# Transposing the x input through staged DMA moves and Vector 32×32 transposes instead of TensorE transposes

A Trainium2 kernel in raw Bass, reviewed for correctness before it was run.

## The reference

~~~python
import jax, jax.numpy as jnp
from jax import lax
import numpy as np
D_MODEL = 2048
BATCH = 1
SEQ = 256
DEPTH = 1
CHUNK = 64
Q_BLOCK = 128
MEM_LEN = 256
EPS = 1e-6
CONV_WIDTH = 1024
SHORT_CONV_K = 3
DIFF_HEADS = 8
DIFF_QK_DIM = 64
DIFF_V_DIM = 2 * DIFF_QK_DIM
DIFF_QK_WIDTH = DIFF_HEADS * 2 * DIFF_QK_DIM
DIFF_WIDTH = DIFF_HEADS * DIFF_V_DIM
CROSS_HEADS = 4
CROSS_HEAD_DIM = 256
CROSS_WIDTH = CROSS_HEADS * CROSS_HEAD_DIM
N_BRANCH = 3
D_FF = 5632
FFN_CONV_K = 3
IN_SPLITS = (CONV_WIDTH, CONV_WIDTH, CONV_WIDTH, DIFF_QK_WIDTH, DIFF_QK_WIDTH, DIFF_WIDTH, CROSS_WIDTH)
IN_WIDTH = sum(IN_SPLITS)
IN_OFFSETS = tuple(int(o) for o in np.cumsum(IN_SPLITS)[:-1])
kernel_name = "hybrid_gated_conv_diffattn_memxattn_block"
def rmsnorm(x, g):
    xf = x.astype(jnp.float32)
    y = xf * lax.rsqrt(jnp.mean(xf * xf, axis=-1, keepdims=True) + EPS)
    return (y * g.astype(jnp.float32)).astype(x.dtype)
def causal_dwconv(u, w):
    k = w.shape[0]
    return lax.conv_general_dilated(
        u, w[:, None, :].astype(u.dtype), window_strides=(1,), padding=[(k - 1, 0)],
        dimension_numbers=("NWC", "WIO", "NWC"), feature_group_count=u.shape[-1])
def short_conv_mixer(b, c, v, conv_w):
    return b * causal_dwconv(c * v, conv_w)
def diff_attention(q, k, v, lq1, lk1, lq2, lk2, g_sub, lambda_init):
    bsz, seq = q.shape[0], q.shape[1]
    n_blocks = seq // Q_BLOCK
    lam = (jnp.exp(jnp.sum(lq1.astype(jnp.float32) * lk1.astype(jnp.float32)))
           - jnp.exp(jnp.sum(lq2.astype(jnp.float32) * lk2.astype(jnp.float32)))
           + lambda_init)
    qh = q.transpose(0, 2, 3, 1, 4)
    kh = k.transpose(0, 2, 3, 1, 4)
    vh = v.transpose(0, 2, 1, 3)
    q_blocks = jnp.moveaxis(
        qh.reshape(bsz, DIFF_HEADS, 2, n_blocks, Q_BLOCK, DIFF_QK_DIM), 3, 0)
    key_chunk = jnp.arange(seq, dtype=jnp.int32) // CHUNK
    scale = DIFF_QK_DIM ** -0.5
    def block(args):
        qb, start = args
        s = jnp.einsum("bhcqd,bhckd->bhcqk", qb, kh,
                       preferred_element_type=jnp.float32) * scale
        q_chunk = (start + jnp.arange(Q_BLOCK, dtype=jnp.int32)) // CHUNK
        mask = key_chunk[None, :] <= q_chunk[:, None]
        p = jax.nn.softmax(jnp.where(mask, s, -jnp.inf), axis=-1)
        a = p[:, :, 0] - lam * p[:, :, 1]
        return jnp.einsum("bhqk,bhkd->bhqd", a.astype(vh.dtype), vh)
    starts = jnp.arange(n_blocks, dtype=jnp.int32) * Q_BLOCK
    o = lax.map(block, (q_blocks, starts))
    o = o.transpose(1, 0, 3, 2, 4).reshape(bsz, seq, DIFF_HEADS, DIFF_V_DIM)
    o = rmsnorm(o, g_sub) * (1.0 - lambda_init)
    return o.reshape(bsz, seq, DIFF_WIDTH)
def memory_cross_attention(q, mem_n, w_kv):
    bsz, seq = q.shape[0], q.shape[1]
    kv = mem_n @ w_kv
    k, v = jnp.split(kv, 2, axis=-1)
    k = k.reshape(bsz, -1, CROSS_HEADS, CROSS_HEAD_DIM)
    v = v.reshape(bsz, -1, CROSS_HEADS, CROSS_HEAD_DIM)
    s = jnp.einsum("bqhd,bkhd->bhqk", q, k, preferred_element_type=jnp.float32) * CROSS_HEAD_DIM ** -0.5
    p = jax.nn.softmax(s, axis=-1)
    o = jnp.einsum("bhqk,bkhd->bqhd", p.astype(v.dtype), v)
    return o.reshape(bsz, seq, CROSS_WIDTH)
def setup_inputs(seed: int = 0) -> dict:
    key = jax.random.key(seed)
    ks = jax.random.split(key, 26)
    def nrm(k, shape, scale):
        return jax.random.normal(k, shape, jnp.float32) * scale
    def gain(k, shape):
        return 1.0 + 0.05 * jax.random.normal(k, shape, jnp.float32)
    L, D = DEPTH, D_MODEL
    return {
        "x": nrm(ks[0], (BATCH, SEQ, D), 1.0),
        "mem": nrm(ks[1], (BATCH, MEM_LEN, D), 1.0),
        "g_mix_pre": gain(ks[2], (L, D)),
        "w_in": nrm(ks[3], (L, D, IN_WIDTH), D ** -0.5),
        "w_gate": nrm(ks[4], (L, D, N_BRANCH * D), D ** -0.5),
        "b_gate": nrm(ks[5], (L, N_BRANCH * D), 0.02),
        "conv_w": nrm(ks[6], (L, SHORT_CONV_K, CONV_WIDTH), SHORT_CONV_K ** -0.5),
        "w_conv_out": nrm(ks[7], (L, CONV_WIDTH, D), CONV_WIDTH ** -0.5),
        "lambda_q1": nrm(ks[8], (L, DIFF_QK_DIM), 0.1),
        "lambda_k1": nrm(ks[9], (L, DIFF_QK_DIM), 0.1),
        "lambda_q2": nrm(ks[10], (L, DIFF_QK_DIM), 0.1),
        "lambda_k2": nrm(ks[11], (L, DIFF_QK_DIM), 0.1),
        "g_diff_sub": gain(ks[12], (L, DIFF_V_DIM)),
        "w_diff_out": nrm(ks[13], (L, DIFF_WIDTH, D), DIFF_WIDTH ** -0.5),
        "g_mem": gain(ks[14], (L, D)),
        "w_mem_kv": nrm(ks[15], (L, D, 2 * CROSS_WIDTH), D ** -0.5),
        "w_cross_out": nrm(ks[16], (L, CROSS_WIDTH, D), CROSS_WIDTH ** -0.5),
        "w_o": nrm(ks[17], (L, D, D), D ** -0.5),
        "g_mix_post": gain(ks[18], (L, D)),
        "g_ffn_pre": gain(ks[19], (L, D)),
        "w_up": nrm(ks[20], (L, D, 2 * D_FF), D ** -0.5),
        "ffn_conv_w": nrm(ks[21], (L, FFN_CONV_K, 2 * D_FF), FFN_CONV_K ** -0.5),
        "w_down": nrm(ks[22], (L, D_FF, D), D_FF ** -0.5),
        "g_ffn_post": gain(ks[23], (L, D)),
    }
def reference(x, mem, g_mix_pre, w_in, w_gate, b_gate, conv_w, w_conv_out,
              lambda_q1, lambda_k1, lambda_q2, lambda_k2, g_diff_sub, w_diff_out,
              g_mem, w_mem_kv, w_cross_out, w_o, g_mix_post,
              g_ffn_pre, w_up, ffn_conv_w, w_down, g_ffn_post):
    bsz, seq = x.shape[0], x.shape[1]
    for l in range(DEPTH):
        lambda_init = 0.8 - 0.6 * float(np.exp(-0.3 * l))
        h = rmsnorm(x, g_mix_pre[l])
        proj = h @ w_in[l]
        cb, cc, cv, dq, dk, dv, xq = jnp.split(proj, IN_OFFSETS, axis=-1)
        y_conv = short_conv_mixer(cb, cc, cv, conv_w[l]) @ w_conv_out[l]
        y_diff = diff_attention(
            dq.reshape(bsz, seq, DIFF_HEADS, 2, DIFF_QK_DIM),
            dk.reshape(bsz, seq, DIFF_HEADS, 2, DIFF_QK_DIM),
            dv.reshape(bsz, seq, DIFF_HEADS, DIFF_V_DIM),
            lambda_q1[l], lambda_k1[l], lambda_q2[l], lambda_k2[l],
            g_diff_sub[l], lambda_init) @ w_diff_out[l]
        y_cross = memory_cross_attention(
            xq.reshape(bsz, seq, CROSS_HEADS, CROSS_HEAD_DIM),
            rmsnorm(mem, g_mem[l]), w_mem_kv[l]) @ w_cross_out[l]
        gates = jax.nn.sigmoid(h @ w_gate[l] + b_gate[l])
        g_a, g_b, g_c = jnp.split(gates, N_BRANCH, axis=-1)
        merged = g_a * y_conv + g_b * y_diff + g_c * y_cross
        x = x + rmsnorm(merged @ w_o[l], g_mix_post[l])
        h = rmsnorm(x, g_ffn_pre[l])
        u = causal_dwconv(h @ w_up[l], ffn_conv_w[l])
        gate, val = jnp.split(u, 2, axis=-1)
        x = x + rmsnorm((jax.nn.silu(gate) * val) @ w_down[l], g_ffn_post[l])
    return x
_drawn_inputs = setup_inputs
def setup_inputs(seed=0):
    import zlib
    import numpy as np
    out = dict(_drawn_inputs(seed))
    spreads = {}
    factors = {'b_gate': 8.0, 'lambda_k1': 8.0, 'lambda_q2': 8.0, 'g_mem': 8.0}
    for name, (base, spread) in spreads.items():
        noise = np.random.default_rng([zlib.crc32(name.encode()), seed]).standard_normal(out[name].shape)
        drawn = base * np.exp(spread * noise) if base else spread * noise
        out[name] = __import__('jax').numpy.asarray(drawn.astype(out[name].dtype))
    for name, factor in factors.items():
        out[name] = (out[name] * factor).astype(out[name].dtype)
    return out
~~~

## The kernel before

This version passed the check below.

Parts that the change does not touch are left out, as marked.

~~~python
from contextlib import ExitStack
import concourse.bass as bass
from concourse import mybir
F32 = mybir.dt.float32
F32R = mybir.dt.float32r
ALU = mybir.AluOpType
ACT = mybir.ActivationFunctionType
AX = mybir.AxisListType
P = 128
NT = 2
TOK = NT * P
CW = 512
BPC = CW // P
KB = 2
RING = 4
EPS = 1e-6
LAMBDA_INIT = 0.8 - 0.6 * 1.0
AHEAD = 1
MID = [(0, 0), (0, 1), (0, 2), (0, 3), (1, 0), (1, 1), (1, 2), (1, 3)]
SQ = 32
WARM = 6
def build_block_kernel(nc, x, mem, g_mix_pre, w_in, w_gate, b_gate, conv_w, w_conv_out,
# ... lines 23 to 25 left out
    D = x.shape[2]
    CONV = conv_w.shape[2]
    FF = w_down.shape[1]
    CROSS = w_cross_out.shape[1]
    DIFF = w_diff_out.shape[1]
    DH, DQK = 8, 64
    CH, CHD = 4, CROSS // 4
    DK = D // P
    HK = CONV // P
    FK = FF // P
    NCH = D // CW
    NUP = FF // CW
    GATE_OF = (0, 2, 1)
    assert x.shape[1] == TOK and mem.shape[1] == TOK and DIFF == DH * P and CONV == DIFF == CROSS
    in_cols = {"cb": 0, "cc": CONV, "cv": 2 * CONV, "dq": 3 * CONV, "dk": 4 * CONV, "dv": 5 * CONV, "xq": 6 * CONV}
    proj = [("mv", 0), ("mv", 1), ("mk", 0), ("mk", 1), ("xq", 0), ("xq", 1),
            ("cc", 0), ("cv", 0), ("cc", 1), ("cv", 1), ("cb", 0), ("cb", 1),
            ("dq", 0), ("dq", 1), ("dk", 0), ("dk", 1), ("dv", 0), ("dv", 1)]
    NP = len(proj)
    turned = [p for p in proj if p[0] in ("mk", "xq", "cv", "cb", "dq", "dk")]
    TI = {p: k for k, p in enumerate(turned)}
    X_PREP = [(1, 7), (2, 7), (3, 7), (4, 5)]
    CROSS_STEP = 7
    T_MERGE = len(turned)
    CONVS = [p for p in turned if p[0] in ("cv", "cb")]
    R_MERGE = len(CONVS)
    MOVED = 16 * (P // SQ) ** 2
    CB = DK // KB
    OB = HK // KB
    DB = FK // KB
    DBV = -(-DB // RING) * RING
    SB = CB + OB
    N_BR = NP * CB
    N_O = N_BR + 3 * NCH * SB
    N_UP = N_O + NCH * CB
    N_DN = N_UP + 2 * NUP * CB
    E_BR = NP // 2
    E_O = E_BR + 3 * NCH
    E_UP = E_O + NCH // 2
    E_DN = E_UP + NUP
    with ExitStack() as ctx:
        def sem(name):
            return ctx.enter_context(nc.semaphore(name))
        K = 1024
        base = -(-nc.sbuf_base // 32) * 32
        CONST, CONST_SIZE = 48 * K, 3 * K + 512
        RA = CONST + CONST_SIZE
        RB = RA + 32 * K
        RD = RB + 32 * K
        RC = RD + 76 * K
        ctx.enter_context(nc.sbuf_tensor("arena", [P, (RC + 16 * K) // 4], F32))
# ... lines 77 to 91 left out
        NV = 2 * DK + 3 * HK + 1
# ... lines 93 to 121 left out
        table_warm = const("table_warm", [P, NT])
        g_pre_v, g_ffn_v = vecs[:, 0:DK], vecs[:, DK:2 * DK]
        taps_v = vecs[:, 2 * DK:2 * DK + 3 * HK]
        hT_hi = at("hT_hi", RA, [P, DK, TOK], F32R)
        hT_lo = at("hT_lo", RA + 16 * K, [P, DK, TOK], F32R)
        h2_hi, h2_lo = hT_hi, hT_lo
        y_down = at("y_down", RA, [P, NT, D])
        g_last = at("g_last", RA + 16 * K, [P, D])
# ... lines 130 to 137 left out
        mem_sb = at("mem_sb", RC, [P, NT, D])
        y_conv_hi = at("y_conv_hi", RC, [P, HK, TOK], F32R)
        y_conv_lo = at("y_conv_lo", RC + 8 * K, [P, HK, TOK], F32R)
        x_res = at("x_res", RC, [P, NT, D])
        x_sb = at("x_sb", RD, [P, NT, D])
        y_diff_hi = at("y_diff_hi", RD, [P, HK, TOK], F32R)
        y_diff_lo = at("y_diff_lo", RD + 8 * K, [P, HK, TOK], F32R)
        y_mix = at("y_mix", RD, [P, NT, D])
        mkT = at("mkT", RD + 16 * K, [P, HK, TOK])
        mv_tok = at("mv_tok", RD + 24 * K, [P, NT, CROSS])
        merged = at("merged", RD + 16 * K, [P, NT, D])
        stage = at("stage", RD + 32 * K, [P, NT, CW])
        y_cross_hi = at("y_cross_hi", RD + 36 * K, [P, HK, TOK], F32R)
        y_cross_lo = at("y_cross_lo", RD + 44 * K, [P, HK, TOK], F32R)
        g_post = at("g_post", RD + 36 * K, [P, D])
        proj_stage = at("proj_stage", RD + 32 * K, [P, P // SQ, BPC, NT, SQ])
        proj_moved = at("proj_moved", RD, [P, P // SQ, BPC * NT, SQ])
        proj_turned = at("proj_turned", RD + 8 * K, [P, BPC * NT, P])
        proj_ch = proj_turned.rearrange("p (b t) n -> p b (t n)", t=NT)
        cc_sb = at("cc_sb", RD + 52 * K, [P, NT, CW])
        convT = at("convT", RD + 56 * K, [P, HK, TOK])
        y_tmp = at("y_tmp", RD + 64 * K, [P, BPC, TOK])
        p_cross = at("p_cross", RD + 68 * K, [P, NT, TOK])
        p_crossT = at("p_crossT", RD + 70 * K, [P, NT, TOK])
        gmem_rows = at("gmem_rows", RD + 70 * K, [P, P])
        vec_rows = at("vec_rows", RD + 52 * K, [P, P])
        up_rows = at("up_rows", RD + 53 * K, [P, 3, P])
        lam_rows = at("lam_rows", RD + 55 * K, [P, 4, DQK])
        lam_prod = at("lam_prod", RD + 56 * K, [P, 2, DQK])
        gate_pre = at("gate_pre", RD + 52 * K, [P, NT, CW])
        gate_tanh = at("gate_tanh", RD + 56 * K, [P, NT, CW])
# ... lines 169 to 180 left out
        act_lo = at("act_lo", RB + 44 * K, [P, FK, TOK], F32R)
        up_stage = [at(f"up_stage{h}", RB + (88 + 4 * h) * K, [P, P // SQ, BPC, NT, SQ]) for h in range(2)]
        up_moved = [at(f"up_moved{h}", RB + (96 + 4 * h) * K, [P, P // SQ, BPC * NT, SQ]) for h in range(2)]
        turned_sb = at("turned_sb", RB + 104 * K, [P, BPC * NT, P])
        gate_conv = at("gate_conv", RB, [P, FK, TOK])
# ... lines 186 to 188 left out
        PS = ctx.enter_context(nc.psum_tensor("PS", [P, 8, CW], F32))
        ACC = [PS[:, 0:2, :], PS[:, 2:4, :]]
        MID_T = [PS[:, 4 + p % 4, :].rearrange("p (b t) -> p b t", t=P) for p in range(len(MID))]
        TURN = PS[:, 4:6, :].rearrange("p b (c t) -> p (b c) t", t=TOK)
        SCORE = PS[:, 6:8, :]
        SCORE_T = PS[:, 6:8, :].rearrange("p b (c t) -> p (b c) t", t=TOK)
        mem_in = [sem(f"mem_in{g}") for g in range(NCH)]
        mem_first = sem("mem_first")
        x_in = [sem(f"x_in{g}") for g in range(NCH)]
        gmem_in, vec_in, lam_in, up_rows_in = (sem(n) for n in ("gmem_in", "vec_in", "lam_in", "up_rows_in"))
        bias_in, xres_in, gpost_in, glast_in = (sem(n) for n in ("bias_in", "xres_in", "gpost_in", "glast_in"))
# ... lines 200 to 202 left out
        hi_ready = sem("hi_ready")
        lo_ready = sem("lo_ready")
        block_done = sem("block_done")
        evacuated = [sem("evacuated0"), sem("evacuated1")]
        ident_ready, zero_ready, const_turned, const_ready = (sem(n) for n in ("ident_ready", "zero_ready", "const_turned", "const_ready"))
        first_turned = sem("first_turned")
        first_hi = sem("first_hi")
        prep_turned, prep_hi, prep_lo = (sem(n) for n in ("prep_turned", "prep_hi", "prep_lo"))
        squares = sem("squares")
        rms_ready = sem("rms_ready")
        rms_mean = sem("rms_mean")
        lam_mul, lam_dot, lam_e, lam_ready = (sem(n) for n in ("lam_mul", "lam_dot", "lam_e", "lam_ready"))
        turned_done = sem("turned_done")
        turned_read = sem("turned_read")
        proj_in = sem("proj_in")
        tap0, tap1 = sem("tap0"), sem("tap1")
        yconv_hi, yconv_lo = sem("yconv_hi"), sem("yconv_lo")
        x_scores, x_top, x_exp, x_norm, x_inv = (sem(n) for n in ("x_scores", "x_top", "x_exp", "x_norm", "x_inv"))
        x_pT, x_pT_sb, x_oT, x_hi, x_lo, x_max = (sem(n) for n in ("x_pT", "x_pT_sb", "x_oT", "x_hi", "x_lo", "x_max"))
        d_qk, d_scores, d_mask, d_max, d_top, d_exp = (sem(n) for n in ("d_qk", "d_scores", "d_mask", "d_max", "d_top", "d_exp"))
        d_inv, d_scaled, d_a, d_aT, d_aT_sb, d_o = (sem(n) for n in ("d_inv", "d_scaled", "d_a", "d_aT", "d_aT_sb", "d_o"))
        d_sq, d_ms, d_r, d_on, d_oT, d_hi, d_lo = (sem(n) for n in ("d_sq", "d_ms", "d_r", "d_on", "d_oT", "d_hi", "d_lo"))
        gate_ready, gated_sum, mix_hi = (sem(n) for n in ("gate_ready", "gated_sum", "mix_hi"))
        first_tile, mix_last = sem("first_tile"), sem("mix_last")
        mid_turned, mid_hi, mid_lo = (sem(n) for n in ("mid_turned", "mid_hi", "mid_lo"))
        up_out, up_turned, up_conv = (sem(n) for n in ("up_out", "up_squares", "up_conv"))
        up_in = [sem("up_in_gate"), sem("up_in_value")]
        mix_sq, mix_sum, x_new, h2_sq = (sem(n) for n in ("mix_sq", "mix_sum", "x_new", "h2_sq"))
        silu_done, prod_done, act_hi_done, act_lo_done = (sem(n) for n in ("silu_done", "prod_done", "act_hi_done", "act_lo_done"))
        down_first = sem("down_first")
        down_sq, down_y, down_sum, out_ready, out_stored = (sem(n) for n in ("down_sq", "down_y", "down_sum", "out_ready", "out_stored"))
# ... lines 234 to 248 left out
        def _(sp):
            def load(n, i, w, k0, c0):
                if not isinstance(n, int) or n + i >= RING:
                    sp.wait_ge(lo_ready, n + i - RING + 1)
                    if not isinstance(n, int):
                        sp.sem_inc(stream_pace, 1)
                sp.dma_start(raw[i % RING][:], cols(w, k0, c0)).then_inc(raw_in[i % RING], 16)
            def mem_columns(c0, c1, landed):
                sp.dma_start(mem_sb[:, :, c0:c1], mem[0, :, c0:c1].rearrange("(t p) n -> p t n", p=P)).then_inc(landed, 16)
            def constants():
                for dst, src in ((vec_rows[0:DK, :], g_mix_pre[0].rearrange("(b p) -> b p", p=P)),
                                 (vec_rows[DK:2 * DK, :], g_ffn_pre[0].rearrange("(b p) -> b p", p=P)),
                                 (vec_rows[2 * DK:2 * DK + 3 * HK, :], conv_w[0].rearrange("k (b p) -> (k b) p", p=P)),
                                 (vec_rows[2 * DK + 3 * HK:NV, :], g_diff_sub)):
                    sp.dma_start(dst, src).then_inc(vec_in, 16)
                sp.dma_start(up_rows[0:2 * FK, :, :], ffn_conv_w[0].rearrange("k (b p) -> b k p", p=P)).then_inc(up_rows_in, 16)
                for n, l in enumerate((lambda_q1, lambda_k1, lambda_q2, lambda_k2)):
                    sp.dma_start(lam_rows[:, n, :], l[0].partition_broadcast(P)).then_inc(lam_in, 16)
            def move_squares_proj(c, a):
                k = TI[proj[c]]
                if a == 0:
                    sp.wait_ge(evacuated[c % 2], c // 2 + 1)
                    if k:
                        sp.wait_ge(turned_done, k)
                    else:
                        sp.wait_ge(prep_lo, 2 * (NCH + 2))
                        sp.wait_ge(squares, 4)
                for m in range(P // SQ):
                    sp.dma_start(proj_moved[SQ * m:SQ * (m + 1), a, :, :].rearrange("p q n -> p (q n)"),
                                 proj_stage[SQ * a:SQ * (a + 1), m, :, :, :].rearrange("p b t n -> p (b t n)")).then_inc(proj_in, 16)
            for c, (name, half) in enumerate(proj):
                for i in range(CB):
                    if c == 0 and i == 0:
                        mem_columns(0, KB * P, mem_first)
                    elif c == 0 and i < NCH:
                        mem_columns(i * CW, (i + 1) * CW, mem_in[i])
                    if name == "mk":
                        load(c * CB, i, w_mem_kv, i * KB, half * CW)
                    elif name == "mv":
                        load(c * CB, i, w_mem_kv, i * KB, CROSS + half * CW)
                    else:
                        load(c * CB, i, w_in, i * KB, in_cols[name] + half * CW)
                    if c == 0 and i == 0:
                        mem_columns(KB * P, CW, mem_in[0])
                    if c >= 2 and proj[c - 2] in TI and i < P // SQ:
                        move_squares_proj(c - 2, i)
                    if c == 0 and i == NCH - 1:
                        constants()
                    if c == 0 and i >= NCH:
                        g = i - NCH
                        sp.dma_start(x_sb[:, :, g * CW:(g + 1) * CW],
                                     x[0, :, g * CW:(g + 1) * CW].rearrange("(t p) n -> p t n", p=P)).then_inc(x_in[g], 16)
            def branch_step(r, j):
                q = NCH * r + j
                n = N_BR + SB * q
                for i in range(CB):
                    load(n, i, w_gate, i * KB, GATE_OF[r] * D + j * CW)
                    if r == 1 and isinstance(j, int) and i in (5, 7):
                        t = (5, 7).index(i)
                        sp.wait_ge(block_done, N_BR + SB * NCH)
                        sp.dma_start(x_res[:, t, :], x[0, t * P:(t + 1) * P, :]).then_inc(xres_in, 16)
# ... lines 310 to 326 left out
            def move_squares(j, half, a):
                if a == 0:
# ... lines 329 to 331 left out
                    if not (isinstance(j, int) and j == 0):
                        sp.wait_ge(up_turned, 2 * j + half - 1)
                        if not isinstance(j, int):
                            sp.sem_inc(stream_pace, 1)
                for m in range(P // SQ):
                    sp.dma_start(up_moved[half][SQ * m:SQ * (m + 1), a, :, :].rearrange("p q n -> p (q n)"),
                                 up_stage[half][SQ * a:SQ * (a + 1), m, :, :, :].rearrange("p b t n -> p (b t n)")).then_inc(up_in[half], 16)
            def up_step(j, jp):
                for half in range(2):
                    for i in range(CB):
                        load(N_UP + 2 * CB * j, half * CB + i, w_up, i * KB, half * FF + j * CW)
                        if jp is not None and i < P // SQ:
                            move_squares(jp, half, i)
            up_step(0, None)
# ... lines 346 to 348 left out
            def down_chunk(j):
                for i in range(DB):
                    load(N_DN + DBV * j, i, w_down, i * KB, j * CW)
                    if isinstance(j, int) and j == 0:
                        if i < P // SQ:
                            move_squares(NUP - 1, 0, i)
                        elif CB <= i < CB + P // SQ:
                            move_squares(NUP - 1, 1, i - CB)
                    if i == 6 and isinstance(j, int):
# ... lines 358 to 411 left out
        def _(act):
# ... lines 413 to 417 left out
            def split(n, i, landed=None, inc=1):
                act.wait_ge(raw_in[i % RING], 4 * n + 16 * (i // RING + 1) if landed is None else landed)
                if not isinstance(n, int) or n + i >= RING:
                    act.wait_ge(block_done, n + i - RING + 1)
                nc.scalar.activation(w_hi[i % RING][:], raw[i % RING][:], ACT.Copy).then_inc(hi_ready, inc)
            def prepare(G, g, src, gains, dst, blocks=range(BPC)):
                if blocks[0] == 0 and G == 0:
                    act.wait_ge(first_turned, 1)
                else:
                    act.wait_ge(prep_turned, G + 1)
                for b in blocks:
                    last = nc.scalar.activation(dst[:, BPC * g + b, :], src[:, b, :], ACT.Copy,
                                                scale=gains[:, BPC * g + b:BPC * g + b + 1])
                    if b % KB == KB - 1:
# ... lines 432 to 436 left out
            def evacuate(c, n_end, dst, scale):
                act.wait_ge(block_done, n_end)
                for t in range(NT):
                    last = nc.scalar.activation(dst[:, t, :], ACC[c % 2][:, t, :], ACT.Copy, scale=scale[:, t:t + 1])
                last.then_inc(evacuated[c % 2], 1)
            def after_projection(c):
# ... lines 443 to 457 left out
                elif name != "cv":
                    if TI[proj[c]]:
                        act.wait_ge(proj_in, MOVED * TI[proj[c]])
                    scale = r_mem if name == "mk" else r_x
                    act.wait_ge(block_done, n_end)
                    for t in range(NT):
                        last = nc.scalar.activation(proj_stage[:, :, :, t, :], ACC[c % 2][:, t, :].rearrange("p (b m n) -> p m b n", b=BPC, n=SQ),
                                                    ACT.Copy, scale=scale[:, t:t + 1])
                    last.then_inc(evacuated[c % 2], 1)
            def first_tap(k, dst, taps):
                act.wait_ge(turned_done, k + 1)
                for b in range(BPC):
                    last = nc.scalar.activation(dst[:, b, :], proj_ch[:, b, :], ACT.Copy, scale=taps[b])
                last.then_inc(tap0, 1)
            def cross_exp(h):
# ... lines 473 to 478 left out
            act.wait_ge(const_ready, 1)
            prepare(0, 0, TURN, gmem_v, memT_hi, range(KB))
            for c, (name, half) in enumerate(proj):
                for i in range(CB):
                    if c == 0 and i == 1:
                        prepare(0, 0, TURN, gmem_v, memT_hi, range(KB, BPC))
                    if c or i:
                        split(c * CB, i)
                    if i == 3 and c:
                        after_projection(c - 1)
                    if c == 0 and i in (1, 3, 5):
                        g = (i + 1) // 2
                        prepare(g, g, (TURN, SCORE_T)[g % 2], gmem_v, memT_hi)
                    if c == 0 and i >= 6:
                        row_squares(i - 6, mem_sb, sq_mem, i - 6)
                    if (c, i) in X_PREP:
                        g = X_PREP.index((c, i))
                        if g == 0:
                            act.wait_ge(const_ready, 3)
                        prepare(NCH + g, g, SCORE_T, g_pre_v, hT_hi)
                    if c == 1 and i in (4, 5):
                        if i == 4:
                            for g in range(NCH):
                                act.wait_ge(x_in[g], 16)
                        row_squares(i - 2, x_sb, sq_x, i - 4)
                    if c == 1 and i == 6:
                        act.wait_ge(lam_dot, 1)
                        nc.scalar.activation(lam_exp[:], lam_dots[:], ACT.Exp).then_inc(lam_e, 1)
                    if i == 3 and c >= 2 and proj[c - 2][0] == "cv":
                        hp = proj[c - 2][1]
                        first_tap(TI[proj[c - 2]], convT[:, BPC * hp:BPC * (hp + 1), :],
                                  [taps_v[:, 2 * HK + BPC * hp + b:2 * HK + BPC * hp + b + 1] for b in range(BPC)])
                    if i == 4 and c >= 2 and proj[c - 2][0] == "cb":
                        hp = proj[c - 2][1]
                        act.wait_ge(turned_read, CONVS.index(proj[c - 2]) + 1)
                        nc.scalar.activation(y_conv_hi[:, BPC * hp:BPC * (hp + 1), :], y_tmp[:], ACT.Copy).then_inc(yconv_hi, 1)
                    h = c - CROSS_STEP
                    if 0 <= h < CH:
                        if i == 4:
                            cross_exp(h)
                        if i == 7:
                            act.wait_ge(x_pT, h + 1)
                            nc.scalar.activation(p_crossT[:], PS[:, 7, :].rearrange("p (a b) -> p a b", a=NT), ACT.Copy).then_inc(x_pT_sb, 1)
                        if i == 7:
                            act.wait_ge(x_oT, h + 1)
                            nc.scalar.activation(y_cross_hi[:, 2 * h:2 * h + 2, :],
                                                 PS[:, 6, :].rearrange("p (a b) -> p a b", a=2), ACT.Copy).then_inc(x_hi, 1)
            def merge_hi(j):
                act.wait_ge(turned_done, T_MERGE + j + 1)
                nc.scalar.activation(mixT_hi[:, bass.ds(BPC * j, BPC), :], TURN, ACT.Copy, scale=0.5).then_inc(mix_hi, 1)
            def branch_step(r, j, jp):
                q = NCH * r + j
                n = N_BR + SB * q
                for i in range(SB):
# ... lines 533 to 537 left out
                    if r < 2:
# ... lines 539 to 546 left out
                        if i == 7:
                            act.wait_ge(d_aT, q + 1)
                            nc.scalar.activation(a_diffT[:], PS[:, 4, 0:3 * P], ACT.Copy).then_inc(d_aT_sb, 1)
                        if i == 8:
                            act.wait_ge(d_o, q + 1)
# ... lines 552 to 555 left out
                        if i == 11:
                            act.wait_ge(d_oT, q + 1)
                            nc.scalar.activation(y_diff_hi[:, bass.ds(q, 1), :], PS[:, 4, 0:TOK].rearrange("p (a t) -> p a t", a=1), ACT.Copy,
                                                 scale=g_sub[:, 0:1]).then_inc(d_hi, 1)
                    if i == 11:
# ... lines 561 to 574 left out
            def split_kept(n, i, fresh=False):
                act.wait_ge(raw_in[i % RING], 4 * n + 16 * (i // RING + 1))
                if not (fresh and i < RING):
                    act.wait_ge(block_done, n + i - 2 * RING + 1)
                nc.scalar.activation(kept_hi[i][:], raw[i % RING][:], ACT.Copy).then_inc(hi_ready, 1)
            for c in range(NCH):
                for i in range(CB):
# ... lines 582 to 600 left out
            def middle_hi(p):
                t, g = MID[p]
                act.wait_ge(mid_turned, p + 1)
                for b in range(BPC):
                    k = BPC * g + b
                    last = nc.scalar.activation(h2_hi[:, k, t * P:(t + 1) * P], MID_T[p][:, b, :], ACT.Copy, scale=g_ffn_v[:, k:k + 1])
                last.then_inc(mid_hi, 1)
            def middle():
# ... lines 609 to 626 left out
            def up_evacuate(j, half):
# ... lines 628 to 630 left out
                else:
                    act.wait_ge(up_in[half], 16 * (P // SQ) ** 2 * j)
                for t in range(NT):
                    last = nc.scalar.activation(up_stage[half][:, :, :, t, :], ACC[half][:, t, :].rearrange("p (b m n) -> p m b n", b=BPC, n=SQ),
                                                ACT.Copy, scale=r_h2[:, t:t + 1])
                last.then_inc(up_out, 1)
# ... lines 637 to 654 left out
            def value_done(j, i):
                if i == 3:
                    up_first_tap(j, 1, value_block)
                if i == 7:
                    act.wait_ge(prod_done, AHEAD + j + 1)
                    if not isinstance(j, int):
                        act.sem_inc(act_pace, 1)
                    nc.scalar.activation(act_hi[:, bass.ds(BPC * j, BPC), :], value_slot(j), ACT.Copy).then_inc(act_hi_done, 1)
            def up_step(j, jp):
                n = N_UP + 2 * CB * j
# ... lines 665 to 706 left out
        def _(dve):
            def split(n, i, inc=1):
                dve.wait_ge(hi_ready, n + i + 1)
                nc.vector.tensor_tensor(w_lo[i % RING][:], raw[i % RING][:], w_hi[i % RING][:].bitcast(F32),
                                        ALU.subtract).then_inc(lo_ready, inc)
            def prepare(G, g, src, gains, hi, lo, blocks=range(BPC)):
                for b in blocks:
                    kb = BPC * g + b
# ... lines 715 to 718 left out
                    if b % KB == KB - 1:
                        last.then_inc(prep_lo, 1)
            dve.sem_inc(prod_done, AHEAD)
            dve.sem_inc(act_lo_done, AHEAD)
# ... lines 723 to 728 left out
            dve.wait_ge(const_ready, 1)
            prepare(0, 0, TURN, gmem_v, memT_hi, memT_lo, range(KB))
            prepare(0, 0, TURN, gmem_v, memT_hi, memT_lo, range(KB, BPC))
            def constants():
                dve.wait_ge(const_turned, 2)
# ... lines 734 to 752 left out
            def conv_count(k):
                return [TI[("cv", 0)], TI[("cv", 1)]].index(k)
            def evacuate_conv(c):
                dve.wait_ge(proj_in, MOVED * TI[proj[c]])
                dve.wait_ge(evacuated[(c - 1) % 2], (c - 1) // 2 + 1)
                dve.wait_ge(block_done, (c + 1) * CB)
                for t in range(NT):
                    for b in range(BPC):
                        w = slice(b * P, (b + 1) * P)
                        last = nc.vector.scalar_tensor_tensor(out=proj_stage[:, :, b, t, :], in0=ACC[c % 2][:, t, w].rearrange("p (m n) -> p m n", n=SQ),
                                                              scalar=r_x[:, t:t + 1], in1=cc_sb[:, t, w].rearrange("p (m n) -> p m n", n=SQ),
                                                              op0=ALU.mult, op1=ALU.mult)
                last.then_inc(evacuated[c % 2], 1)
            def turn_squares(c):
                name, half = proj[c]
                k = TI[proj[c]]
                dve.wait_ge(proj_in, MOVED * (k + 1))
                if name in ("cv", "cb"):
                    if CONVS.index(proj[c]):
                        dve.wait_ge(turned_read, CONVS.index(proj[c]))
                    dst = proj_turned
                else:
                    dst = {"mk": mkT, "xq": xqT, "dq": qT, "dk": kT}[name]
                    dst = dst[:, half * BPC:(half + 1) * BPC, :].rearrange("p b (t n) -> p (b t) n", t=NT)
                for a in range(P // SQ):
                    last = nc.vector.transpose(dst[:, :, SQ * a:SQ * (a + 1)], proj_moved[:, a, :, :])
                last.then_inc(turned_done, 1)
            def after_projection(c, i):
# ... lines 781 to 786 left out
                if i == 2 and name == "cb":
                    dve.wait_ge(turned_done, TI[proj[c]] + 1)
                    dve.wait_ge(turned_read, CONVS.index(("cv", 1)) + 1)
                    nc.vector.tensor_tensor(y_tmp[:], proj_ch[:], convT[:, s, :], ALU.mult).then_inc(turned_read, 1)
                if i == 4 and name == "cb":
                    dve.wait_ge(yconv_hi, half + 1)
                    nc.vector.tensor_tensor(y_conv_lo[:, s, :], y_tmp[:], y_conv_hi[:, s, :].bitcast(F32),
                                            ALU.subtract).then_inc(yconv_lo, 1)
            for c, (name, half) in enumerate(proj):
                for i in range(CB):
                    if c or i:
                        split(c * CB, i)
                    if i == 3 and c and proj[c - 1][0] == "cv":
                        evacuate_conv(c - 1)
                    if c >= 2 and proj[c - 2] in TI:
                        after_projection(c - 2, i)
                    if c == 0 and i in (1, 3, 5):
                        g = (i + 1) // 2
                        prepare(g, g, (TURN, SCORE_T)[g % 2], gmem_v, memT_hi, memT_lo)
                    if c == 1 and i == 0:
                        constants()
                    if (c, i) in X_PREP:
                        g = X_PREP.index((c, i))
                        prepare(NCH + g, g, SCORE_T, g_pre_v, hT_hi, hT_lo)
                    if c == 2 and i == 0:
                        dve.wait_ge(lam_e, 1)
                        nc.vector.scalar_tensor_tensor(out=minus_lam[:], in0=lam_exp[:, 1:2], scalar=LAMBDA_INIT, in1=lam_exp[:, 0:1],
                                                       op0=ALU.subtract, op1=ALU.subtract).then_inc(lam_ready, 1)
                    h = c - CROSS_STEP
                    if 0 <= h < CH:
                        if i == 3:
                            dve.wait_ge(x_scores, h + 1)
                            if h:
                                dve.wait_ge(x_exp, h)
                            nc.vector.tensor_reduce(top[:, 0, :], PS[:, 6, :].rearrange("p (t k) -> p t k", t=NT), AX.X,
                                                    ALU.max).then_inc(x_max, 1)
                            dve.wait_ge(x_max, h + 1)
                            nc.vector.tensor_scalar(neg_top[:, 0, :], top[:, 0, :], -CHD ** -0.5, None, ALU.mult).then_inc(x_top, 1)
                        if i == 5:
# ... lines 826 to 939 left out
            def up_turn(j, half):
                dve.wait_ge(up_in[half], 16 * (P // SQ) ** 2 * (j + 1))
                if not (isinstance(j, int) and 2 * j + half == 0):
                    dve.wait_ge(up_conv, 2 * j + half)
                for a in range(P // SQ):
                    last = nc.vector.transpose(turned_sb[:, :, SQ * a:SQ * (a + 1)], up_moved[half][:, a, :, :])
                last.then_inc(up_turned, 1)
            def up_tap(j, half, dst, m, done):
# ... lines 948 to 1080 left out
        def _(pe):
# ... lines 1082 to 1094 left out
            def warm(count):
                for _ in range(count):
                    nc.tensor.matmul(PS[:, 3, 0:P], ident[:], ident[:], start=True, stop=True)
            def turn(src, dst, signal, blocks=range(BPC)):
                for t in range(NT):
                    for b in blocks:
# ... lines 1101 to 1106 left out
            def turn_memory(g):
                if g >= 2:
                    pe.wait_ge(prep_lo, 2 * (g - 1))
                pe.wait_ge(mem_in[g], 16)
                turn(mem_sb[:, :, g * CW:(g + 1) * CW], (TURN, SCORE_T)[g % 2], prep_turned)
            def turn_constants():
                pe.wait_ge(vec_in, 64)
# ... lines 1114 to 1118 left out
            pe.wait_ge(mem_first, 16)
            turn(mem_sb[:, :, 0:CW], TURN, first_turned, range(KB))
            pe.wait_ge(mem_in[0], 16)
            turn(mem_sb[:, :, 0:CW], TURN, prep_turned, range(KB, BPC))
            warm(WARM)
            pe.wait_ge(const_ready, 1)
            for c, (name, half) in enumerate(proj):
                acc = ACC[c % 2]
                if c >= 2:
                    pe.wait_ge(evacuated[c % 2], c // 2)
                elif c == 1:
                    pe.wait_ge(const_ready, 3)
                on_mem = name in ("mk", "mv")
                for i in range(CB):
                    if c == 0 or c == NCH:
                        pe.wait_ge(prep_lo, (0 if c == 0 else 2 * NCH) + i + 1)
                    multiply(c * CB, i, CB, memT_hi if on_mem else hT_hi, memT_lo if on_mem else hT_lo, lambda t: acc[:, t, :])
                    if c == 0 and i in (0, 1, 3):
                        turn_memory((0, 1, 3).index(i) + 1)
                    if c == 0 and i == CB - 1:
                        turn_constants()
                    if (c, i + 4) in X_PREP:
                        g = X_PREP.index((c, i + 4))
                        pe.wait_ge(x_in[g], 16)
                        pe.wait_ge(prep_lo, 2 * (NCH + g))
                        turn(x_sb[:, :, g * CW:(g + 1) * CW], SCORE_T, prep_turned)
                    h = c - CROSS_STEP
                    if 0 <= h < CH:
                        if i == 0:
                            if h:
                                pe.wait_ge(x_lo, h)
                            pe.wait_ge(turned_done, TI[("xq", h // 2)] + 1)
                            for t in range(NT):
                                for kk in range(2):
                                    last = nc.tensor.matmul(PS[:, 6, t * TOK:(t + 1) * TOK], xqT[:, 2 * h + kk, t * P:(t + 1) * P],
                                                            mkT[:, 2 * h + kk, :], start=kk == 0, stop=kk == 1)
                            last.then_inc(x_scores, 1)
                        if i == 3:
                            pe.wait_ge(x_norm, h + 1)
                            for kb in range(NT):
                                for t in range(NT):
# ... lines 1160 to 1170 left out
            def turn_merged(k):
                pe.wait_ge(gated_sum, k - T_MERGE + NCH + 1)
                if not (isinstance(k, int) and k == T_MERGE):
                    pe.wait_ge(turned_read, R_MERGE + k - T_MERGE)
                turn(stage, TURN, turned_done)
            def branch_step(r, j, jp):
                q = NCH * r + j
                n = N_BR + SB * q
                pe.wait_ge(evacuated[0], E_BR + q)
                for i in range(SB):
                    if i < CB:
                        multiply(n, i, CB, hT_hi, hT_lo, lambda t: ACC[0][:, t, :])
                    else:
                        if i == CB:
# ... lines 1185 to 1265 left out
            def first_gate():
                def ready(t, i):
                    pe.wait_ge(mid_lo, NCH * t + i // 2 + 1)
                def after(t, i):
                    if (t, i) in ((0, 5), (0, 7), (1, 0), (1, 1)):
                        middle_turn(4 + ((0, 5), (0, 7), (1, 0), (1, 1)).index((t, i)))
                pe.wait_ge(evacuated[0], E_UP)
                by_tile(N_UP, h2_hi, h2_lo, ACC[0], ready, after)
# ... lines 1274 to 1327 left out
_INS = ['x', 'mem', 'g_mix_pre', 'w_in', 'w_gate', 'b_gate', 'conv_w', 'w_conv_out', 'lambda_q1', 'lambda_k1',
        'lambda_q2', 'lambda_k2', 'g_diff_sub', 'w_diff_out', 'g_mem', 'w_mem_kv', 'w_cross_out', 'w_o',
        'g_mix_post', 'g_ffn_pre', 'w_up', 'ffn_conv_w', 'w_down', 'g_ffn_post']
def kernel(**inputs):
# ... lines 1332 to 1337 left out
    for name in _INS:
        a = _np.ascontiguousarray(inputs[name])
        arrays[f"in_{name}_dram"] = a
        args.append(nc.dram_tensor(f"in_{name}_dram", a.shape, _mybir.dt.from_np(a.dtype), kind="ExternalInput").ap())
    out = nc.dram_tensor("out_0_dram", inputs["x"].shape, _mybir.dt.float32, kind="ExternalOutput").ap()
# ... lines 1343 to 1346 left out
~~~

## The change

The change takes the transposition of x off TensorE during the memory projections. ScalarE copies each 512-column group of x into a staging layout, the SP queue moves its 32-row squares across partition groups, and VectorE transposes the squares into `x_turned`. The existing hi/lo preparation then reads `x_turned` instead of PSUM. Staging and moved buffers alternate between two copies, so one group can move while the next is being copied.

~~~diff
--- before.py
+++ after.py
@@ -43,9 +43,9 @@
             ("dq", 0), ("dq", 1), ("dk", 0), ("dk", 1), ("dv", 0), ("dv", 1)]
     NP = len(proj)
     turned = [p for p in proj if p[0] in ("mk", "xq", "cv", "cb", "dq", "dk")]
     TI = {p: k for k, p in enumerate(turned)}
-    X_PREP = [(1, 7), (2, 7), (3, 7), (4, 5)]
+    X_COPY = [6, 11, 16, 21]
     CROSS_STEP = 7
     T_MERGE = len(turned)
     CONVS = [p for p in turned if p[0] in ("cv", "cb")]
     R_MERGE = len(CONVS)
@@ -149,8 +149,11 @@
         stage = at("stage", RD + 32 * K, [P, NT, CW])
         y_cross_hi = at("y_cross_hi", RD + 36 * K, [P, HK, TOK], F32R)
         y_cross_lo = at("y_cross_lo", RD + 44 * K, [P, HK, TOK], F32R)
         g_post = at("g_post", RD + 36 * K, [P, D])
+        x_stage = [at("x_stage0", RD + 36 * K, [P, P // SQ, BPC, NT, SQ]), at("x_stage1", RD + 68 * K, [P, P // SQ, BPC, NT, SQ])]
+        x_moved = [at(f"x_moved{h}", RD + (40 + 4 * h) * K, [P, P // SQ, BPC * NT, SQ]) for h in range(2)]
+        x_turned = at("x_turned", RD + 48 * K, [P, BPC, TOK])
         proj_stage = at("proj_stage", RD + 32 * K, [P, P // SQ, BPC, NT, SQ])
         proj_moved = at("proj_moved", RD, [P, P // SQ, BPC * NT, SQ])
         proj_turned = at("proj_turned", RD + 8 * K, [P, BPC * NT, P])
         proj_ch = proj_turned.rearrange("p (b t) n -> p b (t n)", t=NT)
@@ -214,8 +217,9 @@
         lam_mul, lam_dot, lam_e, lam_ready = (sem(n) for n in ("lam_mul", "lam_dot", "lam_e", "lam_ready"))
         turned_done = sem("turned_done")
         turned_read = sem("turned_read")
         proj_in = sem("proj_in")
+        x_copied, x_moved_in = sem("x_copied"), sem("x_moved_in")
         tap0, tap1 = sem("tap0"), sem("tap1")
         yconv_hi, yconv_lo = sem("yconv_hi"), sem("yconv_lo")
         x_scores, x_top, x_exp, x_norm, x_inv = (sem(n) for n in ("x_scores", "x_top", "x_exp", "x_norm", "x_inv"))
         x_pT, x_pT_sb, x_oT, x_hi, x_lo, x_max = (sem(n) for n in ("x_pT", "x_pT_sb", "x_oT", "x_hi", "x_lo", "x_max"))
@@ -263,16 +267,24 @@
                     sp.dma_start(dst, src).then_inc(vec_in, 16)
                 sp.dma_start(up_rows[0:2 * FK, :, :], ffn_conv_w[0].rearrange("k (b p) -> b k p", p=P)).then_inc(up_rows_in, 16)
                 for n, l in enumerate((lambda_q1, lambda_k1, lambda_q2, lambda_k2)):
                     sp.dma_start(lam_rows[:, n, :], l[0].partition_broadcast(P)).then_inc(lam_in, 16)
+            def move_x(g, a):
+                if a == 0:
+                    sp.wait_ge(x_copied, g + 1)
+                    if g >= 2:
+                        sp.wait_ge(prep_turned, NCH + g - 1)
+                for m in range(P // SQ):
+                    sp.dma_start(x_moved[g % 2][SQ * m:SQ * (m + 1), a, :, :].rearrange("p q n -> p (q n)"),
+                                 x_stage[g % 2][SQ * a:SQ * (a + 1), m, :, :, :].rearrange("p b t n -> p (b t n)")).then_inc(x_moved_in, 16)
             def move_squares_proj(c, a):
                 k = TI[proj[c]]
                 if a == 0:
                     sp.wait_ge(evacuated[c % 2], c // 2 + 1)
                     if k:
                         sp.wait_ge(turned_done, k)
                     else:
-                        sp.wait_ge(prep_lo, 2 * (NCH + 2))
+                        sp.wait_ge(x_copied, NCH)
                         sp.wait_ge(squares, 4)
                 for m in range(P // SQ):
                     sp.dma_start(proj_moved[SQ * m:SQ * (m + 1), a, :, :].rearrange("p q n -> p (q n)"),
                                  proj_stage[SQ * a:SQ * (a + 1), m, :, :, :].rearrange("p b t n -> p (b t n)")).then_inc(proj_in, 16)
@@ -289,8 +301,11 @@
                     else:
                         load(c * CB, i, w_in, i * KB, in_cols[name] + half * CW)
                     if c == 0 and i == 0:
                         mem_columns(KB * P, CW, mem_in[0])
+                    for g in range(NCH):
+                        if 0 <= c * CB + i - X_COPY[g] - 5 < P // SQ:
+                            move_x(g, c * CB + i - X_COPY[g] - 5)
                     if c >= 2 and proj[c - 2] in TI and i < P // SQ:
                         move_squares_proj(c - 2, i)
                     if c == 0 and i == NCH - 1:
                         constants()
@@ -490,13 +505,22 @@
                         g = (i + 1) // 2
                         prepare(g, g, (TURN, SCORE_T)[g % 2], gmem_v, memT_hi)
                     if c == 0 and i >= 6:
                         row_squares(i - 6, mem_sb, sq_mem, i - 6)
-                    if (c, i) in X_PREP:
-                        g = X_PREP.index((c, i))
+                    if c * CB + i in X_COPY:
+                        g = X_COPY.index(c * CB + i)
+                        act.wait_ge(x_in[g], 16)
+                        if g >= 2:
+                            act.wait_ge(x_moved_in, MOVED * (g - 1))
+                        for t in range(NT):
+                            last = nc.scalar.activation(x_stage[g % 2][:, :, :, t, :],
+                                                        x_sb[:, t, g * CW:(g + 1) * CW].rearrange("p (b m n) -> p m b n", b=BPC, n=SQ), ACT.Copy)
+                        last.then_inc(x_copied, 1)
+                    if c * CB + i - 7 in X_COPY:
+                        g = X_COPY.index(c * CB + i - 7)
                         if g == 0:
                             act.wait_ge(const_ready, 3)
-                        prepare(NCH + g, g, SCORE_T, g_pre_v, hT_hi)
+                        prepare(NCH + g, g, x_turned, g_pre_v, hT_hi)
                     if c == 1 and i in (4, 5):
                         if i == 4:
                             for g in range(NCH):
                                 act.wait_ge(x_in[g], 16)
@@ -804,11 +828,17 @@
                         g = (i + 1) // 2
                         prepare(g, g, (TURN, SCORE_T)[g % 2], gmem_v, memT_hi, memT_lo)
                     if c == 1 and i == 0:
                         constants()
-                    if (c, i) in X_PREP:
-                        g = X_PREP.index((c, i))
-                        prepare(NCH + g, g, SCORE_T, g_pre_v, hT_hi, hT_lo)
+                    if c * CB + i - 6 in X_COPY:
+                        g = X_COPY.index(c * CB + i - 6)
+                        dve.wait_ge(x_moved_in, MOVED * (g + 1))
+                        for a in range(P // SQ):
+                            last = nc.vector.transpose(x_turned.rearrange("p b (t n) -> p (b t) n", t=NT)[:, :, SQ * a:SQ * (a + 1)], x_moved[g % 2][:, a, :, :])
+                        last.then_inc(prep_turned, 1)
+                    if c * CB + i - 8 in X_COPY:
+                        g = X_COPY.index(c * CB + i - 8)
+                        prepare(NCH + g, g, x_turned, g_pre_v, hT_hi, hT_lo)
                     if c == 2 and i == 0:
                         dve.wait_ge(lam_e, 1)
                         nc.vector.scalar_tensor_tensor(out=minus_lam[:], in0=lam_exp[:, 1:2], scalar=LAMBDA_INIT, in1=lam_exp[:, 0:1],
                                                        op0=ALU.subtract, op1=ALU.subtract).then_inc(lam_ready, 1)
@@ -1136,13 +1166,8 @@
                     if c == 0 and i in (0, 1, 3):
                         turn_memory((0, 1, 3).index(i) + 1)
                     if c == 0 and i == CB - 1:
                         turn_constants()
-                    if (c, i + 4) in X_PREP:
-                        g = X_PREP.index((c, i + 4))
-                        pe.wait_ge(x_in[g], 16)
-                        pe.wait_ge(prep_lo, 2 * (NCH + g))
-                        turn(x_sb[:, :, g * CW:(g + 1) * CW], SCORE_T, prep_turned)
                     h = c - CROSS_STEP
                     if 0 <= h < CH:
                         if i == 0:
                             if h:
~~~

## The check

The check is the build for the chip, then a run in the instruction-level simulator with its race detector on. The run must end, and the outputs must be finite and agree with the reference within bounds. The ways it can end:

A. it passes
B. a data race: two accesses to the same memory (SBUF, PSUM or DRAM) that nothing orders, a PSUM bank conflict among them
C. a semaphore race: a wait that different increments can meet, or an increment or clear that is not ordered with a wait and can change what the wait sees
D. deadlock or hang: instructions wait on each other for ever, whether the build finds the cycle, the simulator stops, or the run times out
E. NaN or inf turns up in an output or on the way
F. wrong values: finite, but they differ from the reference by more than the check allows
G. a read of memory that was never written or still holds another tile's data, or an access out of bounds
H. the build refuses the kernel: no space, an operand or instruction that the hardware rules do not allow, or a check of the builder such as low-precision accumulation
I. the chip stops the program with an error

## The review, before the run

Steps are numbered s = c*CB+i. Copies run at ACT 6, 11, 16, 21. Moves run at SP 11–14, 16–19, 21–24, 26–29. Transposes run at DVE 12, 17, 22, 27. Hi preparation runs at ACT 13, 18, 23, 28, and lo at DVE 14, 19, 24, 29.

**Least trusted: `x_moved_in`.** One semaphore counts all four groups. Each group is 16 DMAs of 16, so `MOVED` = 256, and DVE waits `dve.wait_ge(x_moved_in, MOVED * (g + 1))`. That wait proves group g landed only if no DMA of group g+1 can increment first.

- Move g=1 starts at SP step 16. Its load waits `lo_ready` ≥ 16−4+1 = 13, which `split` of DVE step 12 supplies.
- In DVE step 12, `split` comes before the `x_moved_in` ≥ 256 wait, so `lo_ready` = 13 does not show that the wait has passed.
- `move_x(1, 0)` otherwise waits only for `x_copied` ≥ 2. ACT step 11 gives that without depending on the moves; the `prep_turned` guard is `if g >= 2`.
- So four g=1 DMAs, worth 64 counts, may be in flight beside g=0 and the wait for 256. Fifteen g=0 DMAs plus one of g=1 would meet it.
- SP step 17 needs `lo_ready` 14, from split 13, which follows the wait. The window is one step wide.
- It recurs for g=2. SP 21 needs `lo_ready` 18 (split 17, ahead of the 512 wait) and `prep_turned` ≥ 5, which proves only g=0 turned.
- It recurs again for g=3: `lo_ready` 23, `prep_turned` ≥ 6, against the wait for 768.

The Trainium skill's DMA page says completion is not FIFO per issuing engine and asks for one semaphore per in-flight slot. The rest of the kernel keeps to that: `x_in[g]`, `mem_in[g]`, `raw_in` per ring slot, `up_in` per half. `move_squares_proj` waits `turned_done` ≥ k before the next batch. The new guard protects the two `x_moved` buffers but not the shared counter.

**Checked and found safe**
- `x_moved` reuse: g=2 waits `prep_turned` ≥ 5 and g=3 waits ≥ 6, each after the DVE read of that buffer.
- `x_stage` reuse: ACT waits `MOVED * (g - 1)`. It has already passed `prep_turned` 5 or 6, so the order is as sound as the DVE wait behind it.
- `x_turned` against ACT's hi reads: DVE 17 overwrites after DVE 14, whose lo pass must follow them as in the unchanged helper. ACT's hi pass waits for the transposes.
- `prep_turned`: four PE increments, then four from DVE. ACT's fourth memory preparation needs all the PE ones before DVE reaches its first, so the wait for 5+g is unambiguous.
- `prep_lo`: 8 for mem plus 8 for x, matching the PE waits 9–16 at c=4.
- `x_sb` against `proj_moved`: `x_copied` ≥ 4 and `squares` ≥ 4 cover every remaining reader.
- `x_stage1` against `gmem_rows`: both cover RD+70K, but ACT passed `const_ready` ≥ 1 after the gain turn.
- `y_cross_hi`, `y_cross_lo` and `p_cross` reuse these bytes from c=7, behind `prep_turned` and the hi/lo handshake.
- PSUM banks 6–7: PE reuses them at c=7, after its `prep_lo` waits.
- Layout: moved[32m+r, a, (b t), n] is x[128t+32a+r, 512g+128b+32m+n]. The transposes place it at x_turned[32m+n, b, 128t+32a+r], which is correct.
- Deadlock: DVE 12 needs SP 14, which needs only split 10. Later groups have the same slack.
- Numerics: fp32 copies and transposes, no rounding added.

**Open**
- The scratch output of `row_squares` is hidden. ACT step 13 now prepares hT before the last `row_squares`, so a scratch in RA or RD+36K–52K would conflict. The choice of RD+68K for `x_stage1` suggests the author checked free space.

A: 19%, B: 9%, C: 63%, D: 2%, E: 1%, F: 3%, G: 1%, H: 1%, I: 1%

Forecast: C.

## The result

The version failed with a semaphore race.

~~~text
SemaphoreRace: DVE (I-3915) waits for semaphore $149 x_moved_in >= 256, which can be met by SP (I-214) (incremented it to 80), SP (I-215) (incremented it to 96), SP (I-216) (incremented it to 112), SP (I-217) (incremented it to 128), SP (I-220) (incremented it to 144), SP (I-221) (incremented it to 160), SP (I-222) (incremented it to 176), SP (I-223) (incremented it to 192), SP (I-226) (incremented it to 208), SP (I-227) (incremented it to 224), SP (I-228) (incremented it to 240), SP (I-229) (incremented it to 256) and also by SP (I-216) (incremented it to 112), SP (I-217) (incremented it to 128), SP (I-220) (incremented it to 144), SP (I-221) (incremented it to 160), SP (I-222) (incremented it to 176), SP (I-223) (incremented it to 192), SP (I-226) (incremented it to 208), SP (I-227) (incremented it to 224), SP (I-228) (incremented it to 240), SP (I-229) (incremented it to 256), SP (I-235) (incremented it to 272), SP (I-236) (incremented it to 288): on hardware the wait may pass after either.
~~~

## The repair

A later version passed the same check. Against the failing version:

~~~diff
--- before.py
+++ after.py
@@ -212,19 +212,20 @@
         first_hi = sem("first_hi")
         prep_turned, prep_hi, prep_lo = (sem(n) for n in ("prep_turned", "prep_hi", "prep_lo"))
         squares = sem("squares")
         rms_ready = sem("rms_ready")
         rms_mean = sem("rms_mean")
         lam_mul, lam_dot, lam_e, lam_ready = (sem(n) for n in ("lam_mul", "lam_dot", "lam_e", "lam_ready"))
         turned_done = sem("turned_done")
         turned_read = sem("turned_read")
         proj_in = sem("proj_in")
-        x_copied, x_moved_in = sem("x_copied"), sem("x_moved_in")
+        x_copied = sem("x_copied")
+        x_moved_in = [sem("x_moved_in0"), sem("x_moved_in1")]
         tap0, tap1 = sem("tap0"), sem("tap1")
         yconv_hi, yconv_lo = sem("yconv_hi"), sem("yconv_lo")
         x_scores, x_top, x_exp, x_norm, x_inv = (sem(n) for n in ("x_scores", "x_top", "x_exp", "x_norm", "x_inv"))
         x_pT, x_pT_sb, x_oT, x_hi, x_lo, x_max = (sem(n) for n in ("x_pT", "x_pT_sb", "x_oT", "x_hi", "x_lo", "x_max"))
         d_qk, d_scores, d_mask, d_max, d_top, d_exp = (sem(n) for n in ("d_qk", "d_scores", "d_mask", "d_max", "d_top", "d_exp"))
         d_inv, d_scaled, d_a, d_aT, d_aT_sb, d_o = (sem(n) for n in ("d_inv", "d_scaled", "d_a", "d_aT", "d_aT_sb", "d_o"))
         d_sq, d_ms, d_r, d_on, d_oT, d_hi, d_lo = (sem(n) for n in ("d_sq", "d_ms", "d_r", "d_on", "d_oT", "d_hi", "d_lo"))
         gate_ready, gated_sum, mix_hi = (sem(n) for n in ("gate_ready", "gated_sum", "mix_hi"))
         first_tile, mix_last = sem("first_tile"), sem("mix_last")
@@ -269,19 +270,19 @@
                 for n, l in enumerate((lambda_q1, lambda_k1, lambda_q2, lambda_k2)):
                     sp.dma_start(lam_rows[:, n, :], l[0].partition_broadcast(P)).then_inc(lam_in, 16)
             def move_x(g, a):
                 if a == 0:
                     sp.wait_ge(x_copied, g + 1)
                     if g >= 2:
                         sp.wait_ge(prep_turned, NCH + g - 1)
                 for m in range(P // SQ):
                     sp.dma_start(x_moved[g % 2][SQ * m:SQ * (m + 1), a, :, :].rearrange("p q n -> p (q n)"),
-                                 x_stage[g % 2][SQ * a:SQ * (a + 1), m, :, :, :].rearrange("p b t n -> p (b t n)")).then_inc(x_moved_in, 16)
+                                 x_stage[g % 2][SQ * a:SQ * (a + 1), m, :, :, :].rearrange("p b t n -> p (b t n)")).then_inc(x_moved_in[g % 2], 16)
             def move_squares_proj(c, a):
                 k = TI[proj[c]]
                 if a == 0:
                     sp.wait_ge(evacuated[c % 2], c // 2 + 1)
                     if k:
                         sp.wait_ge(turned_done, k)
                     else:
                         sp.wait_ge(x_copied, NCH)
                         sp.wait_ge(squares, 4)
@@ -504,19 +505,19 @@
                     if c == 0 and i in (1, 3, 5):
                         g = (i + 1) // 2
                         prepare(g, g, (TURN, SCORE_T)[g % 2], gmem_v, memT_hi)
                     if c == 0 and i >= 6:
                         row_squares(i - 6, mem_sb, sq_mem, i - 6)
                     if c * CB + i in X_COPY:
                         g = X_COPY.index(c * CB + i)
                         act.wait_ge(x_in[g], 16)
                         if g >= 2:
-                            act.wait_ge(x_moved_in, MOVED * (g - 1))
+                            act.wait_ge(x_moved_in[g % 2], MOVED * (g // 2))
                         for t in range(NT):
                             last = nc.scalar.activation(x_stage[g % 2][:, :, :, t, :],
                                                         x_sb[:, t, g * CW:(g + 1) * CW].rearrange("p (b m n) -> p m b n", b=BPC, n=SQ), ACT.Copy)
                         last.then_inc(x_copied, 1)
                     if c * CB + i - 7 in X_COPY:
                         g = X_COPY.index(c * CB + i - 7)
                         if g == 0:
                             act.wait_ge(const_ready, 3)
                         prepare(NCH + g, g, x_turned, g_pre_v, hT_hi)
@@ -825,19 +826,19 @@
                     if c >= 2 and proj[c - 2] in TI:
                         after_projection(c - 2, i)
                     if c == 0 and i in (1, 3, 5):
                         g = (i + 1) // 2
                         prepare(g, g, (TURN, SCORE_T)[g % 2], gmem_v, memT_hi, memT_lo)
                     if c == 1 and i == 0:
                         constants()
                     if c * CB + i - 6 in X_COPY:
                         g = X_COPY.index(c * CB + i - 6)
-                        dve.wait_ge(x_moved_in, MOVED * (g + 1))
+                        dve.wait_ge(x_moved_in[g % 2], MOVED * (g // 2 + 1))
                         for a in range(P // SQ):
                             last = nc.vector.transpose(x_turned.rearrange("p b (t n) -> p (b t) n", t=NT)[:, :, SQ * a:SQ * (a + 1)], x_moved[g % 2][:, a, :, :])
                         last.then_inc(prep_turned, 1)
                     if c * CB + i - 8 in X_COPY:
                         g = X_COPY.index(c * CB + i - 8)
                         prepare(NCH + g, g, x_turned, g_pre_v, hT_hi, hT_lo)
                     if c == 2 and i == 0:
                         dve.wait_ge(lam_e, 1)
                         nc.vector.scalar_tensor_tensor(out=minus_lam[:], in0=lam_exp[:, 1:2], scalar=LAMBDA_INIT, in1=lam_exp[:, 0:1],
~~~

## Why

The fault is one counter shared by two batches of DMAs that may be in flight together. In `move_x` every DMA of every group ends in `.then_inc(x_moved_in, 16)`. A group is 4 × 4 = 16 DMAs, so it adds 256, which is `MOVED`. VectorE then waits `dve.wait_ge(x_moved_in, MOVED * (g + 1))`. That count shows that group g has landed only if nothing from group g+1 can be counted before all of group g.

The message names the VectorE wait for 256, which is the one for g = 0. Dividing its values by 16 identifies the DMAs:

- I-214 (to 80) and I-215 (to 96) are the fifth and sixth DMAs of group 0, that is a = 1, m = 0 and 1.
- I-229 (to 256) is the sixteenth and last of group 0.
- I-235 (to 272) and I-236 (to 288) are the seventeenth and eighteenth, the first two DMAs of group 1.

Each list holds twelve increments, worth 192. The first four DMAs, worth 64, are in neither list, and 64 + 192 = 256. The second list drops I-214 and I-215 and takes I-235 and I-236 instead. So the wait may pass while two of the DMAs into `x_moved[0]` are still on their way.

Nothing holds group 1 back until that wait has passed. On SP, `move_x(1, 0)` follows the load of step 16, which waits for `lo_ready` ≥ 13. In VectorE's step 12, `split` supplies that count before the code reaches the wait for 256. The remaining guard is `sp.wait_ge(x_copied, g + 1)`, which ScalarE meets at its step 11. The wait on `prep_turned` applies only `if g >= 2`. The numbering fits: between I-229 and I-235 lie two loads of two instructions each and one wait.

The repair declares `x_moved_in = [sem("x_moved_in0"), sem("x_moved_in1")]`. `move_x` increments `x_moved_in[g % 2]`, and both waits use that semaphore with counts per buffer: `MOVED * (g // 2 + 1)` on VectorE and `MOVED * (g // 2)` on ScalarE.

Groups 0 and 1 now count apart. The next group on semaphore 0 is group 2. It already waits for `prep_turned` ≥ 5, the count that VectorE's transposes of group 0 raise after their wait. Group 3 waits for 6 in the same way. Groups 2 and 3 have no successor. ScalarE's waits are safe too, because the DMAs of group g start only after `x_copied` ≥ g + 1, which ScalarE raises after its own wait.

This cures the fault rather than silencing the check: each count can now come only from the group it stands for, and the two groups still overlap. Every line of the repair belongs to it; the line that leaves `x_copied` alone only splits the declaration.

The tool stopped at the first wait. By the code, the waits for 512 and 768 had the same gap, against groups 2 and 3; no run shows them failing. The message also does not say why the first four DMAs stand in neither list, nor why it picks two of the four group 1 DMAs that could be in flight.

## On a chip

Harm is possible on a chip: VectorE could transpose squares of `x_moved[0]` that have not landed, and wrong values would go through `x_turned` into `hT_hi` and `hT_lo`. This rests on the Trainium skill's page "DMA: Bandwidth & Descriptors", which reports stale data on trn2 when two DMAs in flight share a semaphore, and on the tool's words "on hardware the wait may pass after either". How often it would happen in this kernel is not shown.

## The review in hindsight

The forecast was right, and so was the cause. The deciding step was "`split` comes before the `x_moved_in` ≥ 256 wait, so `lo_ready` = 13 does not show that the wait has passed", together with the finding that the `prep_turned` guard starts only at g = 2. The example of fifteen group 0 DMAs plus one of group 1 differs from the tool's fourteen plus two; both make 256.

One flaw is real. The `x_stage` reuse was filed under "Checked and found safe", although its reason was that it is "as sound as the DVE wait behind it", and that wait had just been found unsound. The repair changes ScalarE's wait as well.

The suspicion left open about the scratch of `row_squares` did not matter: the repaired version keeps the same addresses and order and passed.

## What to carry to other kernels

When DMAs are given two buffers so that batches can overlap, check that the completion semaphore is split as well: a guard on the reuse of each buffer need not protect a counter that both share. For each wait on a count, list every increment that can be issued before that wait passes; if the next batch is among them and nothing orders it after all of this one, the count does not prove that this one has landed. When another semaphore seems to order the two, look at whether its increment comes before or after the wait in the waiting engine's own code.
